# A change to a kernel

A Trainium2 kernel in raw Bass. Each change is traced through the code before it is run; then its result is given, and at the end why.

## The inputs

From the reference program:

~~~python
D_MODEL = 1024
BATCH = 1
SEQ = 1024
DEPTH = 1
ATTN_HEAD_DIM = 64
ATTN_HEADS_PER_GROUP = 4
ATTN_GROUPS = ((128, 1), (512, 4), (2048, 16))
N_ATTN_GROUPS = 3
ATTN_HEADS = ATTN_HEADS_PER_GROUP * N_ATTN_GROUPS
ATTN_WIDTH = ATTN_HEADS * ATTN_HEAD_DIM
ATTN_OUT_WIDTH = ATTN_HEADS_PER_GROUP * ATTN_HEAD_DIM
ATTN_BLOCK = 128
DN_HEADS = 4
DN_HEAD_DIM = 128
DN_WIDTH = DN_HEADS * DN_HEAD_DIM
DN_CONV = 4
DN_CHUNK = 64
D_FF = 2816
FFN_CONV = 3
NORM_EPS = 1e-6
IN_SIZES = (ATTN_WIDTH, ATTN_WIDTH, ATTN_WIDTH,
            3 * DN_WIDTH,
            DN_HEADS, DN_HEADS,
            DN_WIDTH,
            D_MODEL, D_MODEL)
IN_WIDTH = sum(IN_SIZES)
kernel_name = "hybrid_dilated_attn_gated_deltanet_convglu"
_drawn_inputs = setup_inputs
def setup_inputs(seed: int = 0) -> dict:
    key = jax.random.key(seed)
    ks = jax.random.split(key, 20)
    f32 = jnp.float32
    def nrm(k, shape, scale):
        return jax.random.normal(k, shape, f32) * scale
    dt = jnp.exp(jax.random.uniform(ks[5], (DEPTH, DN_HEADS), f32)
                 * (jnp.log(0.1) - jnp.log(0.001)) + jnp.log(0.001))
    return {
        "x": nrm(ks[0], (BATCH, SEQ, D_MODEL), 1.0),
        "norm1_w": 1.0 + nrm(ks[1], (DEPTH, D_MODEL), 0.02),
        "w_in": nrm(ks[2], (DEPTH, D_MODEL, IN_WIDTH), D_MODEL ** -0.5),
        "dn_conv_w": nrm(ks[3], (DEPTH, DN_CONV, 3 * DN_WIDTH), DN_CONV ** -0.5),
        "dn_a_log": jnp.log(jax.random.uniform(ks[4], (DEPTH, DN_HEADS), f32, 1.0, 16.0)),
        "dn_dt_bias": dt + jnp.log(-jnp.expm1(-dt)),
        "dn_onorm_w": 1.0 + nrm(ks[6], (DEPTH, DN_HEAD_DIM), 0.02),
        "w_pa": nrm(ks[7], (DEPTH, ATTN_OUT_WIDTH, D_MODEL), ATTN_OUT_WIDTH ** -0.5),
        "w_pb": nrm(ks[8], (DEPTH, DN_WIDTH, D_MODEL), DN_WIDTH ** -0.5),
        "w_o": nrm(ks[9], (DEPTH, D_MODEL, D_MODEL), D_MODEL ** -0.5),
        "norm2_w": 1.0 + nrm(ks[10], (DEPTH, D_MODEL), 0.02),
        "w_up": nrm(ks[11], (DEPTH, D_MODEL, 2 * D_FF), D_MODEL ** -0.5),
        "ffn_conv_w": nrm(ks[12], (DEPTH, FFN_CONV, 2 * D_FF), FFN_CONV ** -0.5),
        "ffn_conv_b": nrm(ks[13], (DEPTH, 2 * D_FF), 0.01),
        "w_down": nrm(ks[14], (DEPTH, D_FF, D_MODEL), D_FF ** -0.5),
        "final_norm_w": 1.0 + nrm(ks[15], (D_MODEL,), 0.02),
    }
def setup_inputs(seed=0):
    import zlib
    import numpy as np
    out = dict(_drawn_inputs(seed))
    spreads = {}
    factors = {'norm1_w': 4.433,
     'dn_onorm_w': 7.956,
     'norm2_w': 13.966,
     'ffn_conv_b': 27.247,
     'final_norm_w': 8.183}
    for name, (base, spread) in spreads.items():
        noise = np.random.default_rng([zlib.crc32(name.encode()), seed]).standard_normal(out[name].shape)
        drawn = base * np.exp(spread * noise) if base else spread * noise
        out[name] = __import__('jax').numpy.asarray(drawn.astype(out[name].dtype))
    for name, factor in factors.items():
        out[name] = (out[name] * factor).astype(out[name].dtype)
    return out
~~~

## The kernel

This version passes the check below. Parts that the changes do not touch are left out, as marked.

~~~python
from contextlib import ExitStack
import concourse.bass as bass
from concourse import mybir
F32 = mybir.dt.float32
F32R = mybir.dt.float32r
ALU = mybir.AluOpType
ACT = mybir.ActivationFunctionType
AX = mybir.AxisListType.X
P = 128
S = 1024
D = 1024
NT = S // P
KT = D // P
HALF = 512
EPS = 1e-6
# ... lines 16 to 24 left out
NH = 4
# ... lines 26 to 33 left out
FT = FF // P
# ... lines 35 to 40 left out
OL_AT, OH_AT, PRAW_AT, LAST_ROW_AT = 158880, 183456, 208288, 224672
# ... lines 42 to 51 left out
        for kind, col in (("q", COL_Q), ("k", COL_K), ("v", COL_V)):
# ... lines 53 to 71 left out
OFF_PE = ("nv", "load", "ml", "sv0", "sv1", "sv2", "ts", "tl", "ex")
# ... lines 73 to 75 left out
def mixer_schedule(jobs):
    dn = dn_stages()
    items = [("w", 0)]
    ready = []
    units = att_units()
    combine = {}
    free_slot = 0
# ... lines 83 to 88 stand in the diff
            if n and k == 2:
                pk, pt, _ = jobs[n - 1]
# ... lines 91 to 114 left out
            if n == len(jobs) - 1 and k == 4:
                items += [("gload", 0), ("gload", 1)]
            slot = n * KT + k
            if kind == "gate" and t == 0 and k == 0:
# ... lines 119 to 124 stand in the diff
                        start = (n + 1 + i // 2 * 2) * KT
                        combine.setdefault(start, []).append(("cmbA", i))
# ... lines 127 to 133 stand in the diff
                    items.append(("dn",) + dn.pop(0))
                while dn and dn[0][0] in OFF_PE:
                    items.append(("dn",) + dn.pop(0))
# ... lines 137 to 139 left out
def count(seq):
    return {key: n + 1 for n, key in enumerate(seq)}
def build(nc, x, norm1_w, w_in, dn_conv_w, dn_a_log, dn_dt_bias, dn_onorm_w, w_pa, w_pb, w_o,
# ... lines 143 to 145 left out
    w_in2, w_pa2, w_pb2, w_o2, w_up2, w_dn2 = w_in[0], w_pa[0], w_pb[0], w_o[0], w_up[0], w_down[0]
    conv_d = nc.dram_tensor("conv_d", [4 * NH, P, S], F32, kind="Internal").ap()
    og_d = nc.dram_tensor("og_d", [NG, S, AH * OC], F32, kind="Internal").ap()
    ob_d = nc.dram_tensor("ob_d", [NH, P, S], F32, kind="Internal").ap()
# ... lines 150 to 155 stand in the diff
        top.enter_context(nc.allow_non_contiguous_dma(reason="a few small parameter rows"))
        def sem(name):
            return top.enter_context(nc.semaphore(name))
        def psum(name, cols=HALF):
            return top.enter_context(nc.psum_tensor(name, [P, cols], F32))
        def sb(ctx, name, shape, dt=F32):
            return ctx.enter_context(nc.sbuf_tensor(name, shape, dt))
        acc = [psum("acc0", S), psum("acc1", S)]
        bank_ab = psum("bank_ab", S)
        bank_a, bank_b = bank_ab[:, 0:HALF], bank_ab[:, HALF:S]
        att_ps = psum("att_ps", S)
        every = [acc[0][:, 0:HALF], acc[0][:, HALF:S], acc[1][:, 0:HALF], acc[1][:, HALF:S],
                 bank_a[:, :], bank_b[:, :], att_ps[:, 0:HALF], att_ps[:, HALF:S]]
        ident = sb(top, "ident", [P, P])
        ones = sb(top, "ones", [P, P])
        prm = sb(top, "prm", [P, PT_COLS])
        small = sb(top, "small", [P, 32])
        xh_at = nc.sbuf_base
        xh = sb(top, "xh", [P, KT, S], F32R)
        xl_at = nc.sbuf_base
        xl = sb(top, "xl", [P, KT, S], F32R)
        ring = (sb(top, "w_raw", [P, 2, KT, P]), sb(top, "w_high", [P, 2, KT, P], F32R),
                sb(top, "w_low", [P, 2, KT, P], F32R))
# ... lines 179 to 181 left out
        ups = UpRoom(nc, sem, xh, xh_at, xl, xl_at, ring, u_ring[0], nc.sbuf_base)
        mixed, places, ready = mixer(nc, sem, sb, acc, bank_ab, att_ps, ident, ones, prm, small, xh, xl, xd,
              norm1_w, norm2_w, dn_conv_w, ffn_conv_w, ffn_conv_b, w_in2, dn_a_log, dn_dt_bias, dn_onorm_w, conv_d, og_d, ob_d, gate_d, m_d, t_d,
# ... lines 185 to 191 stand in the diff
        KB = 1024
        half = KT // 2
# ... lines 194 to 199 stand in the diff
        self.tiny_at = base + 48 * KB
        assert self.tiny_at + 32 <= ol_at
# ... lines 202 to 204 left out
        rows = [at("u_x03", [P, 4, KT, P], praw_at), at("u_x45", [P, 2, KT, P], oh_at + 8 * KB),
                at("u_x67", [P, 2, KT, P], ol_at + 8 * KB)]
        self.rows = [rows[0][:, st] for st in range(4)] + [rows[1 + j][:, st] for j in range(2) for st in range(2)]
        self.first_rows = [rows[0][:, 2 * j:2 * j + 2] for j in range(2)]
        self.second_rows = [rows[1][:], rows[2][:]]
        raw, wh, wl = ring
        self.raw_at = base - 3 * 8 * KB
        self.raw = [at("u_raw_even", [P, 2, KT, P], ol_at + 8 * KB), raw]
        sums_at = [oh_at + 20 * KB, oh_at + 22 * KB, last_row_at, last_row_at + 2 * KB]
        self.sums = [at(f"u_s{n + 1}", [P, half, P], sums_at[n]) for n in range(4)]
        self.low_room = [at(f"f_w_low{n}", [P, HALF], sums_at[n], F32R) for n in range(4)]
# ... lines 216 to 220 left out
        self.cv = at("u_conv", [P, 2, S], oh_at + 8 * KB)
        self.gh2 = at("f_gh", [P, 2, S], praw_at, F32R)
        self.gl2 = at("f_gl", [P, 2, S], praw_at + 8 * KB, F32R)
# ... lines 224 to 230 stand in the diff
        def t(n):
            return self.th[n][:], self.tl[n][:]
        b00, b10, b11 = block(lo, slice(0, HALF)), block(hi, slice(0, HALF)), block(hi, slice(HALF, S))
        self.moving = [b00, t(2), t(3), t(1), b10, b11, t(4)]
        self.s_full, self.s_high, self.s_low = sem("u_t_full"), sem("u_t_high"), sem("u_t_low")
        self.s_raw = s_raw
        self.s_sum, self.s_vhi, self.s_vlo = sem("u_sums"), sem("u_own_high"), sem("u_own_low")
        self.s_acc = sem("u_acc_done")
    def source(self, t, q):
        raw, half = self.raw[t % 2], KT // 2
        return [raw[:, 0, 0:half], self.sums[1][:], self.sums[2][:], self.sums[0][:], raw[:, 0, half:KT],
                self.sums[3][:], raw[:, 1, half:KT]][q]
    def load(self, sp, t, w_up2):
        for j in range(2):
            load_columns(sp, self.raw[t % 2][:, j], w_up2[:, t * P + j * FF:(t + 1) * P + j * FF], self.s_raw[t % 2])
# ... lines 246 to 248 left out
        raw, half = self.raw[t % 2], KT // 2
# ... lines 250 to 267 left out
        summed = {1: 2, 2: 3, 3: 1, 5: 4}
# ... lines 269 to 285 left out
    ss, ms, rstd, mhalf = small[:, 0:8], small[:, 8:16], small[:, 16:24], small[:, 24:32]
    raw, wh, wl = ring
# ... lines 288 to 292 left out
    s_sq, s_ms, s_rstd, s_xn = sem("n_squares"), sem("n_mean_square"), sem("n_rstd"), sem("n_scaled")
    s_tr, s_hi, s_lo, s_prm, s_prt = (sem("n_transposed"), sem("n_high"), sem("n_low"),
                                      sem("n_params_ready"), sem("n_params_transposed"))
    rows = 2 * FT
# ... lines 297 to 322 left out
        def square(i):
            act.wait_ge(s_x[i], 16)
            if i:
                act.wait_ge(s_sq, i)
            nc.scalar.activation(junk, xs[i], ACT.Square, accum_out=ss[:, i:i + 1]).then_inc(s_sq, 1)
# ... lines 328 to 356 left out
        def mean_square(i):
            dve.wait_ge(s_sq, i + 1)
            nc.vector.tensor_scalar(ms[:, i:i + 1], ss[:, i:i + 1], 1.0 / D, EPS, ALU.mult,
                                    ALU.add).then_inc(s_ms, 1)
# ... lines 361 to 445 left out
    items = mixer_schedule(jobs)
# ... lines 447 to 451 left out
    dn = [it[1:] for it in items if it[0] == "dn" and it[1] not in OFF_PE]
# ... lines 453 to 470 left out
    raw, wh, wl = ring
# ... lines 472 to 474 left out
    s_acc, s_taken = sem("m_acc_done"), sem("m_acc_taken")
# ... lines 476 to 494 left out
    s_gst = [sem("m_gate_stored0"), sem("m_gate_stored1")]
# ... lines 496 to 599 left out
        def slot(h):
            return 2 * (h % 2) + h // 2
# ... lines 602 to 1309 left out
    mixed = (x_sync, x_scalar, x_gpsimd, x_vector, x_tensor)
    assert (ol_at, oh_at, praw_at, rows_at[-1]) == (OL_AT, OH_AT, PRAW_AT, LAST_ROW_AT)
    places = (rows_at, y_at, praw_at, gates, oh, ol)
    ready = (s_taken, s_attk, att_no[("cmbT", NT - 1)], s_obl, len(ob_no), s_gst, s_co, s_gate)
    return mixed, places, ready
def merge_and_project(nc, sem, acc, every, ident, small, prm, xh, xl, w_pa2, w_pb2, w_o2, places, ready,
                      gate_d, xd, h_d, w_up2, ring, g_ring, u_ring, ups):
    ss, ms, rstd, mhalf = small[:, 0:8], small[:, 8:16], small[:, 16:24], small[:, 24:32]
# ... lines 1318 to 1322 left out
    raw, wh, wl = ring
# ... lines 1324 to 1327 left out
    s_y1, s_t, s_y2, s_yh, s_yl = (sem("g_first_term"), sem("g_second_term"), sem("g_y_ready"), sem("g_y_high"),
                                   sem("g_y_low"))
    s_praw = [sem(f"p_w_loaded{j}") for j in range(KT // PAIR)]
    s_phi, s_plo, s_x = sem("p_w_high"), sem("p_w_low"), sem("p_x_loaded")
    s_k, s_bank, s_mm, s_h = sem("p_k_done"), sem("p_bank_done"), sem("p_product"), sem("p_h_added")
    s_sq, s_ms, s_rstd, s_xn = sem("p_squares"), sem("p_mean_square"), sem("p_rstd"), sem("p_scaled")
# ... lines 1334 to 1342 left out
    xn, junk = [gates[:, 0, 0, :], gates[:, 1, 1, :]], gates[:, 0, 1, :]
    xf = ups.rows
    t2 = [[every[6], every[7]], [every[0], every[1]], [every[2], every[3]], [every[0], every[1]],
          [every[2], every[3]], [every[0], every[1]], [every[4], every[5]], [every[6], every[7]]]
    acc_a, acc_b = acc[1], acc[0]
    def slot(m):
        return (NJ + m) % 2
    def m_sync(sp):
        def load(m):
            sp.wait_ge(s_wlo, m - 1)
            load_branch_columns(sp, raw[:, slot(m)], m, w_pa2, w_pb2, s_raw[slot(m)])
            sp.wait_ge(x_gst[m % 2], 16 * ((KT + m) // 2 + 1))
            sp.wait_ge(s_y2, m - 1)
            sp.dma_start(gates[:, m % 2], gate_d.rearrange("(j m) p c -> m p j c", j=2)[m]
                         ).then_inc(s_gate[m % 2], 16)
# ... lines 1358 to 1372 left out
        for st in range(NT):
# ... lines 1374 to 1379 left out
        for st in range(NT):
# ... lines 1381 to 1386 left out
        def split(m):
            act.wait_ge(s_raw[slot(m)], 32 * (m // 2 + 1))
            act.wait_ge(s_pb, m - 1)
            nc.scalar.activation(wh[:, slot(m), 0:NW], raw[:, slot(m), 0:NW], ACT.Copy).then_inc(s_whi, 1)
# ... lines 1391 to 1414 left out
        for st in range(NT + 1):
# ... lines 1416 to 1452 left out
        for st in range(NT + 1):
# ... lines 1454 to 1484 left out
        def add(half, st):
            cols = slice(half * HALF, (half + 1) * HALF)
            nc.vector.tensor_tensor(h[st][:, cols], h[st][:, cols], every[st], ALU.add).then_inc(s_h, 1)
# ... lines 1488 to 1494 left out
        for st in range(NT):
            dve.wait_ge(s_bank, st + 1)
            add(0, st)
        for st in range(NT):
# ... lines 1499 to 1510 left out
        half = KT // 2
        def by_tile(n, j):
            return ups.tf[n][:].rearrange("p k (s c) -> p s k c", c=P)[:, 2 * j:2 * j + 2]
        def combine(n, first, second):
            for j in range(2):
                nc.vector.tensor_tensor(by_tile(n, j), first(j), second(j), ALU.subtract).then_inc(ups.s_full, 1)
# ... lines 1517 to 1589 left out
        for st in range(NT):
# ... lines 1591 to 1604 left out
    def first_half(pe, j):
        pe.wait_ge(u_wlo, j + 1)
        if j == 0:
            pe.wait_ge(s_lo, NT // 2)
        for k in range(KT):
# ... lines 1610 to 1616 stand in the diff
    s_acc = ups.s_acc
    s_prod, s_one, s_mix = sem("u_product_done"), sem("u_first_copied"), sem("u_mixed")
# ... lines 1619 to 1681 stand in the diff
        @block.sync
        def _(sp):
            x_sync(sp)
            m_sync(sp)
# ... lines 1686 to 1702 stand in the diff
            for t in range(1, FT):
# ... lines 1704 to 1733 stand in the diff
            x_scalar(act)
            m_scalar(act)
            def tap0(t, j):
                if t == 0:
                    act.wait_ge(s_acc, j + 1)
                    act.wait_ge(ups.s_full, 8)
                else:
                    act.wait_ge(s_mix, NP * t if j else NP * t - 1)
                    act.wait_ge(s_glu, t)
                w = PT_FFN + (FCONV - 1) * 2 * FT + j * FT + t
                b = PT_BIAS + j * FT + t
                nc.scalar.activation(cv[:, j, :], banks(t)[j][:], ACT.Identity, bias=prm[:, b:b + 1],
                                     scale=prm[:, w:w + 1]).then_inc(s_tap0, 1)
            def silu(t):
                act.wait_ge(s_taken, 2 * t + 1)
                nc.scalar.activation(cv[:, 0, :], cv[:, 0, :], ACT.Silu).then_inc(s_silu, 1)
# ... lines 1750 to 1785 stand in the diff
                tap0(t - 1, 1)
# ... lines 1787 to 1792 left out
                silu(t - 1)
                for q in range(1, 6):
# ... lines 1795 to 1816 stand in the diff
            x_gpsimd(pool)
            m_gpsimd(pool)
            for t in range(1, FT):
# ... lines 1820 to 1822 left out
                if t < LAST:
# ... lines 1824 to 1839 stand in the diff
                                        ALU.pow).then_inc(s_rstd, 1)
        @block.vector
        def _(dve):
            x_vector(dve)
            m_vector(dve)
            def taps(t, j):
                dve.wait_ge(s_tap0, 2 * t + 1 + j)
                for tap in (1, 2):
                    w = PT_FFN + (FCONV - 1 - tap) * 2 * FT + j * FT + t
                    ins = nc.vector.scalar_tensor_tensor(cv[:, j, tap:S], banks(t)[j][:, 0:S - tap], prm[:, w:w + 1],
                                                         cv[:, j, tap:S], ALU.mult, ALU.add)
                    if tap == 1:
                        ins.then_inc(s_tap, 1)
                        dve.wait_ge(s_tap, 2 * t + 1 + j)
                    else:
                        ins.then_inc(s_taken, 1)
            def gated(t):
                dve.wait_ge(s_taken, 2 * t + 2)
                dve.wait_ge(s_silu, t + 1)
                if t:
                    dve.wait_ge(s_gst, 16 * t)
                nc.vector.tensor_tensor(ups.glu, halves(cv[:, 0, :]), halves(cv[:, 1, :]), ALU.mult).then_inc(s_glu, 1)
            def mix(t, n):
                gate, value = banks(t)
                a, b, d, x = gate[:, 0:HALF], gate[:, HALF:S], value[:, 0:HALF], value[:, HALF:S]
                dve.wait_ge(s_prod, NP * (t - 1) + (2, 3, 4, 4, 5, 6, 7)[n])
                if n == 0:
                    dve.wait_ge(s_one, t)
                if n not in (0, 4):
                    dve.wait_ge(s_mix, NP * (t - 1) + {1: 1, 2: 1, 3: 2, 5: 3, 6: 2}[n])
# ... lines 1870 to 1892 stand in the diff
                taps(t - 1, 0)
                if t == 1:
                    mix(t, 0)
                taps(t - 1, 1)
# ... lines 1897 to 1928 stand in the diff
            x_tensor(pe)
            m_tensor(pe)
            def whole_turn():
                for j in range(2):
                    pe.wait_ge(s_wlo, j + 1)
                    for k in range(KT):
                        mm = product3(nc, acc[j], wh[:, j, k, :], wl[:, j, k, :], xh[:, k, :], xl[:, k, :],
                                      HALVES[1:2], k == 0, k == KT - 1)
                    mm.then_inc(s_acc, 1)
            def turn(t):
                gate, value = banks(t)
                a, b, d, x = gate[:, 0:HALF], gate[:, HALF:S], value[:, 0:HALF], value[:, HALF:S]
                for q, to in enumerate((a, d, b, x, a, b, d)):
# ... lines 1942 to 1948 left out
                    if q == 4:
                        pe.wait_ge(s_one, t)
                    if q == 5:
                        pe.wait_ge(s_mix, NP * (t - 1) + 2)
                    if q == 6:
                        pe.wait_ge(s_mix, NP * (t - 1) + 1)
                    high, low = ups.moving[q]
                    for k in range(KT // 2):
                        for j, (w, x) in enumerate(((ups.vh[q], high), (ups.vh[q], low), (ups.vl[q], high))):
# ... lines 1958 to 2001 stand in the diff
        "norm2_w", "w_up", "ffn_conv_w", "ffn_conv_b", "w_down", "final_norm_w"]
def kernel(**inputs):
# ... lines 2004 to 2009 left out
    for name in _INS:
        a = _np.ascontiguousarray(inputs[name])
        arrays[f"in_{name}_dram"] = a
        args.append(nc.dram_tensor(f"in_{name}_dram", a.shape, _mybir.dt.from_np(a.dtype), kind="ExternalInput").ap())
    for i, (shape, dtype) in enumerate(_OUTS):
        dt = _mybir.dt.from_np(_np.dtype(dtype))
        args.append(nc.dram_tensor(f"out_{i}_dram", shape, dt, kind="ExternalOutput").ap())
# ... lines 2017 to 2019 left out
~~~

## The check

Each version is built for the chip and then run in the instruction-level simulator with its race detector on. The run must end, and the outputs must be finite and agree with the reference within bounds. A version can fail by a data race, a semaphore race, a deadlock, NaN or inf, wrong values, a read of memory that it has not written, or a refusal by the build. The simulator fills memory that was never written with NaN and refuses most reads of bytes that still belong to an earlier tile.

## Change 1, to the kernel above

~~~diff
--- before.py
+++ after.py
@@ -83,6 +83,8 @@
     GAP = {"a_qk": 3, "a_pT": 2, "a_pv": 1}
     for n, (kind, t, _) in enumerate(jobs):
         for k in range(KT):
+            beside = bool(ready)
+            placed = False
             items.append(("mm", n, k))
             if k == 0:
                 items.append(("w", n + 1))
@@ -119,6 +121,7 @@
                 free_slot = max(free_slot, slot + 3)
             if slot >= free_slot and ready:
                 items.append(ready.pop(0))
+                placed = True
                 free_slot = slot + GAP[items[-1][0]]
                 if items[-1] == ("a_pv", units[-1]):
                     for i in range(NT):
@@ -127,7 +130,7 @@
                         combine[start + (9 if i % 2 else 4)] = [("cmb", i)]
                         combine[start + (12 if i % 2 else 7)] = [("cmbT", i)]
             items += combine.pop(slot, [])
-            if n > 1 + 3 * NH and dn and k % 2 == 1:
+            if n > 1 + 3 * NH and dn and (placed if beside else k % 2 == 1):
                 if dn[0][0] == "rest":
                     dn.pop(0)
                 else:
@@ -150,6 +153,7 @@
     gate_d = nc.dram_tensor("gate_d", [2 * KT, P, S], F32, kind="Internal").ap()
     h_d = nc.dram_tensor("h_d", [S, D], F32, kind="Internal").ap()
     glu_d = nc.dram_tensor("glu_d", [FT, P, S], F32, kind="Internal").ap()
+    gsum_d = nc.dram_tensor("gsum_d", [FT, P, HALF], F32, kind="Internal").ap()
     m_d = nc.dram_tensor("m_d", [NT, NBLK, NH, BASE, BASE], F32, kind="Internal").ap()
     t_d = nc.dram_tensor("t_d", [NT, NBLK, NH, 2, BASE, BASE], F32, kind="Internal").ap()
     with ExitStack() as top:
@@ -185,7 +189,7 @@
               w_pa2, w_pb2, ring, m_ring, g_ring)
         merged, merged_banks = merge_and_project(nc, sem, acc, every, ident, small, prm, xh, xl, w_pa2, w_pb2, w_o2, places, ready,
                                    gate_d, xd, h_d, w_up2, ring, g_ring, u_ring, ups)
-        ffn(nc, sem, sb, mixed, merged, merged_banks, acc, bank_ab, att_ps, every, prm, small, xh, xl, w_up2, w_dn2, h_d, glu_d, final_norm_w,
+        ffn(nc, sem, sb, mixed, merged, merged_banks, acc, bank_ab, att_ps, every, prm, small, xh, xl, w_up2, w_dn2, h_d, glu_d, gsum_d, final_norm_w,
             outd, ring, u_ring, xl_at, ups)
 class UpRoom:
     def __init__(self, nc, sem, xh, xh_at, xl, xl_at, ring, s_raw, base):
@@ -194,6 +198,7 @@
         def at(name, shape, offset, dt=F32):
             return nc.alloc_sbuf_tensor_at(name, shape, dt, offset=offset)
         self.t_at = base
+        self.xh_at = xh_at
         places = {1: (base, base + 8 * KB), 2: (base + 16 * KB, base + 24 * KB), 4: (base + 32 * KB, base + 40 * KB)}
         ol_at, oh_at, praw_at, last_row_at = OL_AT, OH_AT, PRAW_AT, LAST_ROW_AT
         places[3] = (ol_at, ol_at + 16 * KB)
@@ -224,7 +229,8 @@
         free_low = at("u_free_low", [P, 4, S], xl_at)
         free_high = at("u_free_high", [P, 4, S], xh_at)
         self.one, self.two, self.three, self.four = (free_low[:, k, HALF:S] for k in range(4))
-        self.glu, self.first_glu = free_high[:, 0:2, HALF:S], free_high[:, 2:4, HALF:S]
+        self.glu = free_high[:, 0:2, HALF:S]
+        self.gsum, self.gback = free_high[:, 2, HALF:S], free_high[:, 3, HALF:S]
         lo, hi = slice(0, half), slice(half, KT)
         def block(ks, cols):
             return xh[:, ks, cols], xl[:, ks, cols]
@@ -1610,7 +1616,7 @@
             product3(nc, acc[j], wh[:, j, k, :], wl[:, j, k, :], xh[:, k, :], xl[:, k, :], HALVES[0:1],
                      k == 0, k == KT - 1)
     return (m_sync, m_scalar, m_gpsimd, m_vector, m_tensor), s_f
-def ffn(nc, sem, sb, mixed, merged, merged_banks, acc, bank_ab, att_ps, every, prm, small, xh, xl, w_up2, w_dn2, h_d, glu_d, final_norm_w,
+def ffn(nc, sem, sb, mixed, merged, merged_banks, acc, bank_ab, att_ps, every, prm, small, xh, xl, w_up2, w_dn2, h_d, glu_d, gsum_d, final_norm_w,
         outd, ring, u_ring, xl_at, ups):
     raw, wh, wl = ring
     s_raw, s_whi, s_wlo = u_ring
@@ -1619,63 +1625,77 @@
     s_tap0, s_tap, s_taken = sem("u_tap0"), sem("u_tap1"), sem("u_acc_taken")
     s_silu, s_glu, s_gst = sem("u_silu"), sem("u_glu"), sem("u_glu_stored")
     NHALF = D // HALF
-    GROUP = 4
-    BODY = FT - GROUP
     LAST = FT - 1
     NP = 7
-    tail = [(1, kk) for kk in range(BODY, FT)]
-    lead = [(1, kk) for kk in range(BODY - GROUP, BODY)]
-    prep = [(0, kk) for kk in range(FT)] + [(1, kk) for kk in range(BODY - GROUP)]
-    for pair in zip(lead, tail):
-        prep += pair
-    pos = count(prep)
-    s_draw = [sem(f"f_w_loaded{j}") for j in range(4)]
-    s_dhi, s_dlo = sem("f_w_high"), sem("f_w_low")
-    s_gh, s_gl = sem("f_glu_high"), sem("f_glu_low")
+    KH = FT // 2
+    NTH = NT // 2
+    TAIL = 3
+    RING = 4
+    NS = NP * KH
+    steps = [(p, kk) for p in range(NP) for kk in range(KH)]
+    glu_summed, w_summed = (3, 5), (0, 1, 2, 6)
+    summed = [(w, p, kk) for p, kk in steps for w, ps in (("glu", glu_summed), ("w", w_summed)) if p in ps]
+    ahead = RING + 4
+    sum_no = count([("turn", t) for t in range(LAST)] + summed[0:ahead] + [("turn", LAST)] + summed[ahead:])
+    adds = []
+    for p, to in enumerate(("00", "u/01", "u/10/11", "01 11", "00", "01", "10")):
+        for i in range(NTH):
+            for name in to.replace(" ", "/").split("/"):
+                adds.append((p, i, name))
+    add_no = count(adds)
+    s_draw = [sem(f"f_loaded{j}") for j in range(RING)]
+    s_high, s_low = sem("f_high"), sem("f_low")
+    s_comb, s_sst, s_sback = sem("f_combined"), sem("f_glu_sum_stored"), sem("f_glu_sum_back")
     s_k, s_bank, s_sum = sem("f_k_done"), sem("f_bank_done"), sem("f_summed")
     s_h, s_fw = sem("f_h_loaded"), sem("f_norm_loaded")
     s_sq, s_ms, s_rstd = sem("f_squares"), sem("f_mean_square"), sem("f_rstd")
     s_first, s_y, s_y2, s_out = sem("f_first_weighted"), sem("f_scaled_first"), sem("f_scaled_second"), sem("f_out_stored")
     ss, ms, rstd, mhalf = small[:, 0:8], small[:, 8:16], small[:, 16:24], small[:, 24:32]
     KB = 1024
-    cv, gh2, gl2 = ups.cv, ups.gh2, ups.gl2
+    cv = ups.cv
     ss0 = nc.alloc_sbuf_tensor_at("f_ss0", [P, 8], F32, offset=ups.tiny_at)
-    tail_w = nc.alloc_sbuf_tensor_at("f_tail_w", [P, GROUP, 2, HALF], F32R, offset=ups.t_at)
-    glu_ring = nc.alloc_sbuf_tensor_at("f_glu_raw", [P, 4, NHALF, HALF], F32, offset=ups.t_at + 16 * KB)
-    fw = nc.alloc_sbuf_tensor_at("f_fw", [P, NHALF, HALF], F32, offset=ups.t_at + 32 * KB)
-    junk = nc.alloc_sbuf_tensor_at("f_junk", [P, HALF], F32, offset=ups.t_at + 36 * KB)
-    high_room = nc.alloc_sbuf_tensor_at("f_w_high", [P, 4, HALF], F32R, offset=ups.raw_at)
+    g_high, g_low = (room.rearrange("p a (b c) -> p (a b) c", c=HALF) for room in (ups.gh2[:], ups.gl2[:]))
+    w_high = nc.alloc_sbuf_tensor_at("f_w_high", [P, RING, HALF], F32R, offset=ups.raw_at)
+    room = nc.alloc_sbuf_tensor_at("f_raw", [P, RING, 3, HALF], F32, offset=OL_AT)
+    t1 = nc.alloc_sbuf_tensor_at("f_t1", [P, KH, HALF], F32, offset=ups.t_at + 16 * KB)
+    t2 = nc.alloc_sbuf_tensor_at("f_t2", [P, KH, HALF], F32, offset=ups.xh_at)
+    running = nc.alloc_sbuf_tensor_at("f_running", [P, NTH, HALF], F32, offset=ups.xh_at + 2 * KH * KB)
+    fw = nc.alloc_sbuf_tensor_at("f_fw", [P, NHALF, HALF], F32, offset=ups.raw_at + 8 * KB)
+    junk = nc.alloc_sbuf_tensor_at("f_junk", [P, HALF], F32, offset=ups.raw_at + 12 * KB)
     rows_of_h = nc.alloc_sbuf_tensor_at("f_h", [P, NT, NHALF, HALF], F32, offset=xl_at)
     h = [rows_of_h[:, st] for st in range(NT)]
     def banks(t):
         return (bank_ab, att_ps) if t % 2 else (acc[0], acc[1])
-    def quarter(t, s):
-        return t[:, s // 2, 4 * (s % 2):4 * (s % 2) + 4, :].rearrange("p a c -> p (a c)")
-    def draw(p):
-        return quarter(ups.raw[0], (p - 1) % 4)
-    def dhi(half, kk):
-        if (half, kk) in tail:
-            return tail_w[:, kk - BODY, 0, :]
-        return high_room[:, (half * FT + kk) % 4, :]
-    def dlo(half, kk):
-        if (half, kk) in tail:
-            return tail_w[:, kk - BODY, 1, :]
-        return ups.low_room[(half * FT + kk) % 4][:]
-    def graw(p):
-        return ups.first_glu if p == 1 else glu_ring[:, (p - 2) % 4]
-    def loaded(eng, p):
-        eng.wait_ge(s_draw[(p - 1) % 4], 32 * ((p - 1) // 4 + 1))
-    def gh(half, kk):
-        return xh[:, 2 * (kk - BODY), :] if (half, kk) in tail else gh2[:, (half * FT + kk) % 2, :]
-    def gl(half, kk):
-        return xh[:, 2 * (kk - BODY) + 1, :] if (half, kk) in tail else gl2[:, (half * FT + kk) % 2, :]
+    def row_banks(p):
+        return every[NTH:NT] if p % 2 else every[0:NTH]
+    def result(i, name):
+        if name == "u":
+            return running[:, i, :]
+        return h[NTH * int(name[0]) + i][:, int(name[1]), :]
+    def early(st):
+        return 0 if st < NTH else 1
+    early_end = [add_no[4, st, "00"] if st < NTH else add_no[3, st - NTH, "11"] for st in range(NT)]
+    late_end = [add_no[5, st, "01"] if st < NTH else add_no[6, st - NTH, "10"] for st in range(NT)]
+    squares = [(0, st) for st in (4, 5, 6, 7, 0, 1, 2, 3)] + [(1, st) for st in range(NT)]
+    square_no = count(squares)
+    def slot(n):
+        return room[:, n % RING]
+    loads = [3 if p == 5 else 2 for p, _ in steps]
+    def loaded(eng, n):
+        eng.wait_ge(s_draw[n % RING], 16 * sum(loads[n % RING:n + 1:RING]))
+    def glu_raw(n):
+        return slot(n)[:, 0, :]
+    def w_raw(n):
+        p, kk = steps[n]
+        return t2[:, kk, :] if p == 1 else t1[:, kk, :] if p == 3 else slot(n)[:, 1, :]
     def halves(ap):
         return ap.rearrange("p (a c) -> p a c", a=NHALF)
     def wait_used(eng, n):
-        if n == FT - 1:
-            eng.wait_ge(s_bank, NT)
+        p, kk = steps[n]
+        if kk == KH - 1:
+            eng.wait_ge(s_bank, NTH * (p + 1))
         else:
-            eng.wait_ge(s_k, n + 1 if n < FT else n)
+            eng.wait_ge(s_k, p * (KH - 1) + kk + 1)
     x_sync, x_scalar, x_gpsimd, x_vector, x_tensor = mixed
     m_sync, m_scalar, m_gpsimd, m_vector, m_tensor = merged
     with nc.Block() as block:
@@ -1686,17 +1706,38 @@
             def store_glu(t):
                 sp.wait_ge(s_glu, t + 1)
                 sp.dma_start(halves(glu_d[t]), ups.glu).then_inc(s_gst, 16)
-            def load(p):
-                half, kk = prep[p - 1]
-                if p > 4:
-                    sp.wait_ge(s_dlo, p - 4)
-                sp.dma_start(draw(p), w_dn2[kk * P:(kk + 1) * P, half * HALF:(half + 1) * HALF]
-                             ).then_inc(s_draw[(p - 1) % 4], 16)
-                if half == 0:
-                    sp.wait_ge(s_gst, 16 * (kk + 1))
-                if p > 5:
-                    sp.wait_ge(s_gl, p - 4)
-                sp.dma_start(graw(p), halves(glu_d[kk])).then_inc(s_draw[(p - 1) % 4], 16)
+            def store_sum(t):
+                sp.wait_ge(s_comb, sum_no["turn", t])
+                sp.dma_start(gsum_d[t], ups.gsum).then_inc(s_sst, 16)
+            def load_back(t):
+                sp.wait_ge(s_sst, 16 * (t - KH + 1))
+                sp.wait_ge(s_comb, t)
+                sp.dma_start(ups.gback, gsum_d[t - KH]).then_inc(s_sback, 16)
+            def load(n):
+                p, kk = steps[n]
+                if n >= RING:
+                    sp.wait_ge(s_low, 2 * (n - RING + 1))
+                first, second = slice(0, HALF), slice(HALF, S)
+                tile = kk + KH if p in (4, 5, 6) else kk
+                done = s_draw[n % RING]
+                if p in (1, 2):
+                    t = kk + KH if p == 1 else kk
+                    sp.wait_ge(s_sst, 16 * (t + 1))
+                    sp.dma_start(glu_raw(n), gsum_d[t]).then_inc(done, 16)
+                else:
+                    sp.wait_ge(s_gst, 16 * (tile + 1))
+                    sp.dma_start(glu_raw(n), glu_d[tile][:, second if p in (3, 6) else first]).then_inc(done, 16)
+                if p == 3:
+                    sp.wait_ge(s_gst, 16 * FT)
+                    sp.dma_start(slot(n)[:, 1, :], glu_d[kk + KH][:, second]).then_inc(done, 16)
+                    return
+                if p == 5:
+                    sp.dma_start(slot(n)[:, 2, :], gsum_d[kk + KH]).then_inc(done, 16)
+                r = (kk if p in (0, 2) else kk + KH) * P
+                if p == 0:
+                    sp.dma_start(slot(n)[:, 1:3, :], halves(w_dn2[r:r + P, :])).then_inc(done, 16)
+                else:
+                    sp.dma_start(slot(n)[:, 1, :], w_dn2[r:r + P, second if p in (1, 5) else first]).then_inc(done, 16)
             sp.wait_ge(ups.s_full, 8)
             sp.wait_ge(ups.s_vlo, 1)
             ups.load(sp, 2, w_up2)
@@ -1704,30 +1745,32 @@
                 sp.wait_ge(ups.s_vlo, NP * t)
                 if t + 2 < FT:
                     ups.load(sp, t + 2, w_up2)
-                if t == LAST - 1:
-                    load(1)
                 store_glu(t - 1)
-            sp.wait_ge(s_prod, NP * (LAST - 1) + 2)
-            for p in range(2, 5):
-                load(p)
-            store_glu(LAST)
-            for p in range(5, len(prep) + 1):
-                load(p)
-                if p == 5:
+                store_sum(t - 1)
+                if t >= KH:
+                    load_back(t)
+            sp.wait_ge(s_prod, NP * (LAST - 1) + 3)
+            for n in range(NS):
+                if n == 2 * RING:
+                    store_glu(LAST)
+                    store_sum(LAST)
+                load(n)
+                if n == 2 * RING:
                     sp.wait_ge(s_prod, NP * LAST)
                     sp.wait_ge(s_mix, NP * LAST)
-                if p < 5 + NT:
-                    st = p - 5
+                if 2 * RING <= n < 2 * RING + NT:
+                    st = n - 2 * RING
                     sp.dma_start(h[st], halves(h_d[st * P:(st + 1) * P, :])).then_inc(s_h, 16)
-                if p == 5 + NT:
+                if n == 2 * RING + NT:
                     sp.dma_start(fw[:], final_norm_w.rearrange("(a c) -> a c", a=NHALF).unsqueeze(0)
                                  .to_broadcast([P, NHALF, HALF])).then_inc(s_fw, 16)
             for st in range(NT):
                 rows = halves(outd[st * P:(st + 1) * P, :])
+                e = early(st)
                 sp.wait_ge(s_y2, st + 1)
-                sp.dma_start(rows[:, 1, :], h[st][:, 1, :]).then_inc(s_out, 16)
+                sp.dma_start(rows[:, 1 - e, :], h[st][:, 1 - e, :]).then_inc(s_out, 16)
                 sp.wait_ge(s_y, st + 1)
-                sp.dma_start(rows[:, 0, :], h[st][:, 0, :]).then_inc(s_out, 16)
+                sp.dma_start(rows[:, e, :], h[st][:, e, :]).then_inc(s_out, 16)
             sp.wait_ge(s_out, 32 * NT)
         @block.scalar
         def _(act):
@@ -1750,36 +1793,34 @@
             def first_copy(t):
                 act.wait_ge(s_prod, NP * (t - 1) + 1)
                 nc.scalar.activation(ups.one, banks(t)[0][:, 0:HALF], ACT.Copy).then_inc(s_one, 1)
-            def glu_high(p):
-                half, kk = prep[p - 1]
-                n = half * FT + kk
-                loaded(act, p)
-                if (half, kk) not in tail and n >= 2:
-                    wait_used(act, n - 2)
-                if prep[p - 1] == tail[0]:
+            def split(n):
+                p, kk = steps[n]
+                loaded(act, n)
+                if n >= RING:
+                    wait_used(act, n - RING)
+                else:
+                    act.wait_ge(ups.s_vlo, NP * LAST)
+                for what, to, src in (("w", w_high[:, n % RING, :], w_raw(n)), ("glu", g_high[:, n % RING, :], glu_raw(n))):
+                    if (what, p, kk) in sum_no and not (what == "w" and p == 0):
+                        act.wait_ge(s_comb, sum_no[what, p, kk])
+                    nc.scalar.activation(to, src, ACT.Copy).then_inc(s_high, 1)
+            def square(late, st):
+                act.wait_ge(s_sum, (late_end if late else early_end)[st])
+                if square_no[late, st] > 1:
+                    act.wait_ge(s_sq, square_no[late, st] - 1)
+                half = 1 - early(st) if late else early(st)
+                to = ss if late else ss0
+                nc.scalar.activation(junk[:], h[st][:, half, :], ACT.Square, accum_out=to[:, st:st + 1]).then_inc(s_sq, 1)
+            def keep(i):
+                act.wait_ge(s_sum, add_no[0, i, "00"])
+                if i == 0:
                     act.wait_ge(s_prod, NP * LAST)
-                    act.wait_ge(s_gst, 16 * FT)
-                nc.scalar.activation(halves(gh(half, kk)), graw(p), ACT.Copy).then_inc(s_gh, 1)
-            def down_high(p):
-                half, kk = prep[p - 1]
-                n = half * FT + kk
-                loaded(act, p)
-                if (half, kk) not in tail:
-                    if n >= 4:
-                        wait_used(act, n - 4)
-                    else:
-                        act.wait_ge(ups.s_vlo, NP * LAST)
-                nc.scalar.activation(dhi(half, kk), draw(p), ACT.Copy).then_inc(s_dhi, 1)
-            def square(half, st):
-                act.wait_ge(s_sum, half * NT + st + 1)
-                if half or st:
-                    act.wait_ge(s_sq, half * NT + st)
-                to = ss if half else ss0
-                nc.scalar.activation(junk[:], h[st][:, half, :], ACT.Square, accum_out=to[:, st:st + 1]).then_inc(s_sq, 1)
+                nc.scalar.activation(running[:, i, :], row_banks(0)[i], ACT.Copy).then_inc(s_one, 1)
             def scale_first(st):
                 act.wait_ge(s_rstd, st + 1)
-                act.wait_ge(s_first, st + 1)
-                nc.scalar.activation(h[st][:, 0, :], h[st][:, 0, :], ACT.Copy,
+                act.wait_ge(s_first, square_no[0, st])
+                e = early(st)
+                nc.scalar.activation(h[st][:, e, :], h[st][:, e, :], ACT.Copy,
                                      scale=rstd[:, st:st + 1]).then_inc(s_y, 1)
             tap0(0, 0)
             for t in range(1, FT):
@@ -1795,22 +1836,33 @@
                     if t < LAST:
                         act.wait_ge(s_prod, NP * (t - 1) + q + 1)
                         ups.high(nc, act, t + 1, q)
-                if t == LAST:
-                    for p in (1, 2):
-                        down_high(p)
-                        glu_high(p)
-                tap0(t, 0)
-            tap0(LAST, 1)
-            silu(LAST)
-            for p in range(3, len(prep) + 1):
-                down_high(p)
-                glu_high(p)
-                if prep[p - 1][0] == 1 and 2 <= prep[p - 1][1] < 2 + NT:
-                    square(0, prep[p - 1][1] - 2)
-            for st in range(NT + 1):
+                if t < LAST:
+                    tap0(t, 0)
+            for n in range(NS):
+                p, kk = steps[n]
+                split(n)
+                if n == RING - 1:
+                    tap0(LAST, 0)
+                if n == RING:
+                    tap0(LAST, 1)
+                if n == RING + 1:
+                    silu(LAST)
+                i = kk - RING - 1
+                if 0 <= i < NTH:
+                    if p == 1:
+                        keep(i)
+                    if p == 4:
+                        square(0, NTH + i)
+                    if p == 5:
+                        square(0, i)
+                    if p == 6:
+                        square(1, i)
+            for st in range(NTH):
+                scale_first(st)
+            for st in range(NTH, NT + 1):
                 if st < NT:
                     square(1, st)
-                if st:
+                if st > NTH:
                     scale_first(st - 1)
         @block.gpsimd
         def _(pool):
@@ -1824,16 +1876,11 @@
                     ups.add_up(nc, pool, t + 1, (1, 2, 3, 4))
                     for q in range(6):
                         ups.low(nc, pool, t + 1, q)
-            for p in range(1, len(prep) + 1):
-                half, kk = prep[p - 1]
-                pool.wait_ge(s_gh, p)
-                nc.gpsimd.tensor_tensor(halves(gl(half, kk)), graw(p), halves(gh(half, kk)).bitcast(F32),
-                                        ALU.subtract).then_inc(s_gl, 1)
-                if half == 1 and 6 <= kk < 6 + NT:
-                    st = kk - 6
-                    pool.wait_ge(s_fw, 16)
-                    pool.wait_ge(s_sq, st + 1)
-                    nc.gpsimd.tensor_tensor(h[st][:, 0, :], h[st][:, 0, :], fw[:, 0, :], ALU.mult).then_inc(s_first, 1)
+            pool.wait_ge(s_fw, 16)
+            for late, st in squares[0:NT]:
+                e = early(st)
+                pool.wait_ge(s_sq, square_no[late, st])
+                nc.gpsimd.tensor_tensor(h[st][:, e, :], h[st][:, e, :], fw[:, e, :], ALU.mult).then_inc(s_first, 1)
             for st in range(NT):
                 pool.wait_ge(s_ms, st + 2)
                 nc.gpsimd.tensor_tensor(rstd[:, st:st + 1], ms[:, st:st + 1], mhalf[:, 0:1],
@@ -1870,23 +1917,72 @@
                 to, full, part = [(ups.two, ups.one, d), (ups.three, ups.two, b), (ups.four, ups.two, x),
                                   (x, ups.three, x), (a, ups.one, a), (b, ups.four, b), (d, ups.three, d)][n]
                 nc.vector.tensor_tensor(to, full, part, ALU.add).then_inc(s_mix, 1)
-            def down_low(p):
-                half, kk = prep[p - 1]
-                dve.wait_ge(s_dhi, p)
-                nc.vector.tensor_tensor(dlo(half, kk), draw(p), dhi(half, kk).bitcast(F32),
-                                        ALU.subtract).then_inc(s_dlo, 1)
-            def add(half, st):
-                dve.wait_ge(s_bank, half * NT + st + 1)
-                nc.vector.tensor_tensor(h[st][:, half, :], h[st][:, half, :], every[st], ALU.add
-                                        ).then_inc(s_sum, 1)
+            def glu_sum(t):
+                first, second = ups.glu[:, 0, :], ups.glu[:, 1, :]
+                dve.wait_ge(s_glu, t + 1)
+                if t:
+                    dve.wait_ge(s_sst, 16 * t)
+                if t < KH:
+                    nc.vector.tensor_tensor(ups.gsum, first, second, ALU.subtract).then_inc(s_comb, 1)
+                else:
+                    dve.wait_ge(s_sback, 16 * (t - KH + 1))
+                    nc.vector.tensor_tensor(ups.gsum, second, ups.gback, ALU.subtract).then_inc(s_comb, 1)
+            def combine(n):
+                p, kk = steps[n]
+                glu, w, more = (slot(n)[:, j, :] for j in range(3))
+                for what, to, x, y, op in {
+                        0: [("w", t1[:, kk, :], more, w, ALU.subtract)],
+                        1: [("w", t2[:, kk, :], w, t1[:, kk, :], ALU.subtract)],
+                        2: [("w", w, t2[:, kk, :], w, ALU.subtract)],
+                        3: [("glu", glu, glu, w, ALU.add)],
+                        5: [("glu", glu, glu, more, ALU.subtract)],
+                        6: [("w", w, w, t2[:, kk, :], ALU.subtract)]}.get(p, []):
+                    loaded(dve, n)
+                    if p == 0 and kk == KH - 3:
+                        dve.wait_ge(s_prod, NP * LAST)
+                    if p == 1:
+                        dve.wait_ge(s_comb, sum_no["w", 0, kk])
+                        if kk == 0:
+                            dve.wait_ge(s_gst, 16 * FT)
+                            dve.wait_ge(s_sst, 16 * FT)
+                    if p == 2:
+                        dve.wait_ge(s_comb, sum_no["w", 1, kk])
+                    nc.vector.tensor_tensor(to, x, y, op).then_inc(s_comb, 1)
+            def lows(n):
+                for j, (to, src, high) in enumerate(((ups.low_room[n % RING][:], w_raw(n), w_high[:, n % RING, :]),
+                                                     (g_low[:, n % RING, :], glu_raw(n), g_high[:, n % RING, :]))):
+                    dve.wait_ge(s_high, 2 * n + j + 1)
+                    nc.vector.tensor_tensor(to, src, high.bitcast(F32), ALU.subtract).then_inc(s_low, 1)
+            def prepare(n):
+                if n + 1 < NS:
+                    combine(n + 1)
+                lows(n)
+            def add(p, i):
+                dve.wait_ge(s_bank, NTH * p + i + 1)
+                if p == 1:
+                    dve.wait_ge(s_one, LAST + i + 1)
+                bank = row_banks(p)[i]
+                mine = [key[2] for key in adds if key[0:2] == (p, i)]
+                for name in mine:
+                    to = result(i, name)
+                    before = [add_no[key] for key in adds[0:add_no[p, i, name] - 1] if key[1:] == (i, name)]
+                    if before:
+                        dve.wait_ge(s_sum, before[-1])
+                    if name != "u" and "u" in mine:
+                        dve.wait_ge(s_sum, add_no[p, i, "u"])
+                        part = running[:, i, :]
+                    else:
+                        part = bank
+                    nc.vector.tensor_tensor(to, to, part, ALU.add).then_inc(s_sum, 1)
             def mean_square(st):
-                dve.wait_ge(s_sq, NT + st + 1)
+                dve.wait_ge(s_sq, square_no[1, st])
                 nc.vector.tensor_scalar(ms[:, st:st + 1], ss[:, st:st + 1], 1.0 / D, ss0[:, st:st + 1], ALU.mult,
                                         ALU.add).then_inc(s_ms, 1)
             def scale_second(st):
                 dve.wait_ge(s_rstd, st + 1)
-                nc.vector.scalar_tensor_tensor(h[st][:, 1, :], h[st][:, 1, :], rstd[:, st:st + 1], fw[:, 1, :], ALU.mult,
-                                               ALU.mult).then_inc(s_y2, 1)
+                late = 1 - early(st)
+                nc.vector.scalar_tensor_tensor(h[st][:, late, :], h[st][:, late, :], rstd[:, st:st + 1], fw[:, late, :],
+                                               ALU.mult, ALU.mult).then_inc(s_y2, 1)
             for t in range(1, FT):
                 if t > 1:
                     mix(t - 1, 6)
@@ -1897,32 +1993,49 @@
                 if t > 1:
                     mix(t, 0)
                 gated(t - 1)
-                for n in range(1, 6):
-                    mix(t, n)
-            for p in (1, 2):
-                down_low(p)
-            mix(LAST, 6)
-            taps(LAST, 0)
-            taps(LAST, 1)
-            gated(LAST)
-            early = pos[(1, 1)]
-            for p in range(3, early + 1):
-                down_low(p)
-            dve.wait_ge(s_h, 16 * NT)
-            for st in range(NT):
-                add(0, st)
-            for p in range(early + 1, len(prep) + 1):
-                down_low(p)
-            dve.wait_ge(s_sq, NT)
-            nc.vector.tensor_scalar(ss0[:], ss0[:], 1.0 / D, EPS, ALU.mult, ALU.add).then_inc(s_ms, 1)
-            dve.wait_ge(s_ms, 1)
-            dve.wait_ge(s_fw, 16)
-            for st in range(NT + 2):
+                if t < LAST:
+                    for n in range(1, 4):
+                        mix(t, n)
+                    glu_sum(t - 1)
+                    mix(t, 4)
+                    mix(t, 5)
+                else:
+                    glu_sum(t - 1)
+                    for n in range(1, 4):
+                        mix(t, n)
+            combine(0)
+            for n in range(NS):
+                p, kk = steps[n]
+                prepare(n)
+                if n < 3:
+                    mix(LAST, 4 + n)
+                if n == RING:
+                    taps(LAST, 0)
+                if n == RING + 1:
+                    taps(LAST, 1)
+                if n == ahead - 2:
+                    gated(LAST)
+                    glu_sum(LAST)
+                if p and RING <= kk < RING + NTH:
+                    if p == 1 and kk == RING:
+                        dve.wait_ge(s_h, 16 * NT)
+                    add(p - 1, kk - RING)
+                if p == NP - 1:
+                    if kk == KH - 2:
+                        dve.wait_ge(s_sq, NT)
+                        nc.vector.tensor_scalar(ss0[:], ss0[:], 1.0 / D, EPS, ALU.mult, ALU.add).then_inc(s_ms, 1)
+                        dve.wait_ge(s_ms, 1)
+                        dve.wait_ge(s_fw, 16)
+                        for st in range(NTH):
+                            mean_square(st)
+            for st in range(NTH):
+                scale_second(st)
+            for st in range(NTH, NT + 2):
                 if st < NT:
-                    add(1, st)
-                if 1 <= st <= NT:
+                    add(NP - 1, st - NTH)
+                if NTH < st <= NT:
                     mean_square(st - 1)
-                if st >= 2:
+                if st >= NTH + 2:
                     scale_second(st - 2)
         @block.tensor
         def _(pe):
@@ -1958,44 +2071,45 @@
                             mm = nc.tensor.matmul(to, w[:, k, :], x[:, k, :], start=k == 0 and j == 0,
                                                   stop=k == KT // 2 - 1 and j == 2)
                     mm.then_inc(s_prod, 1)
-            def down(half, kk, st):
-                rows = slice(st * P, (st + 1) * P)
-                a, b = gh(half, kk), gl(half, kk)
-                for n, (x, w) in enumerate(((a, dhi(half, kk)), (a, dlo(half, kk)), (b, dhi(half, kk)))):
-                    mm = nc.tensor.matmul(every[st], x[:, rows], w, start=kk == 0 and n == 0,
-                                          stop=kk == FT - 1 and n == 2)
+            def down(n, i):
+                p, kk = steps[n]
+                rows = slice(i * P, (i + 1) * P)
+                a, b = g_high[:, n % RING, :], g_low[:, n % RING, :]
+                c, d = w_high[:, n % RING, :], ups.low_room[n % RING][:]
+                for j, (x, w) in enumerate(((a, c), (a, d), (b, c))):
+                    mm = nc.tensor.matmul(row_banks(p)[i], x[:, rows], w, start=kk == 0 and j == 0,
+                                          stop=kk == KH - 1 and j == 2)
                 return mm
-            def ready(half, kk):
-                pe.wait_ge(s_gl, pos[(half, kk)])
-                pe.wait_ge(s_dlo, pos[(half, kk)])
+            def ready(n):
+                pe.wait_ge(s_low, 2 * n + 2)
+            def bank_free(p, i):
+                if p < 2:
+                    pe.wait_ge(s_taken, 2 * (LAST - 1 + p) + 1 + i // 2)
+                else:
+                    last = [n for key, n in add_no.items() if key[0:2] == (p - 2, i)]
+                    pe.wait_ge(s_sum, max(last))
+                    if p == 2:
+                        pe.wait_ge(s_one, LAST + i + 1)
             whole_turn()
             pe.wait_ge(merged_banks, 2 * NT)
             for t in range(1, FT):
                 turn(t)
-            pieces = [(kk, tiles) for tiles in ((0, 1, 2, 3), (4, 5), (6, 7)) for kk in (0, 1)]
-            for n, (kk, tiles) in enumerate(pieces):
-                ready(0, kk)
-                pe.wait_ge(s_taken, 2 * LAST + n // 2)
-                for st in tiles:
-                    mm = down(0, kk, st)
-                if n >= 4:
+            for n in range(NS - TAIL):
+                p, kk = steps[n]
+                ready(n)
+                for i in range(NTH):
+                    if kk == 0:
+                        bank_free(p, i)
+                    mm = down(n, i)
+                    if kk == KH - 1:
+                        mm.then_inc(s_bank, 1)
+                if kk < KH - 1:
                     mm.then_inc(s_k, 1)
-            for half in range(NHALF):
-                for kk in range(0 if half else 2, BODY if half else FT):
-                    ready(half, kk)
-                    for st in range(NT):
-                        if half and kk == 0:
-                            pe.wait_ge(s_sum, st + 1)
-                        mm = down(half, kk, st)
-                        if not half and kk == FT - 1:
-                            mm.then_inc(s_bank, 1)
-                    if half or kk < FT - 1:
-                        mm.then_inc(s_k, 1)
-            for _, kk in tail:
-                ready(1, kk)
-            for st in range(NT):
-                for _, kk in tail:
-                    mm = down(1, kk, st)
+            for i in range(NTH):
+                for n in range(NS - TAIL, NS):
+                    if i == 0:
+                        ready(n)
+                    mm = down(n, i)
                 mm.then_inc(s_bank, 1)
 _OUTS = [((1, S, D), "float32")]
 _INS = ["x", "norm1_w", "w_in", "dn_conv_w", "dn_a_log", "dn_dt_bias", "dn_onorm_w", "w_pa", "w_pb", "w_o",
~~~

### Trace

1. The hunks in order.
 - `mixer_schedule`: the condition that places a "dn" item.
 - `gsum_d`, a DRAM tensor [22,128,512], passed into `ffn`.
 - `UpRoom`: `xh_at` kept; `first_glu` becomes `gsum` and `gback`.
 - `ffn` setup: 77 steps (7 products of 11), new rooms, sems and tables.
 - Sync: `store_sum`, `load_back`, new `load`, output order.
 - Scalar: `split`, `keep`, `square`, `scale_first`. Pool: split lows removed.
 - Vector: `glu_sum`, `combine`, `lows`, `add`. Tensor: `down(n, i)`, `bank_free`, tail of 3.

2. Schedule. Does a "dn" item get lost or reordered? `dn.pop(0)` still takes items in order; only the slot moves. With `beside` true an item follows each `ready.pop(0)`; once `ready` is empty, `k % 2 == 1` returns. The printed tables come from `items`. The lines that close the schedule and the mixer bodies are left out, so this stays a residual risk.

3. Algebra. A = glu transposed, B = `w_dn2`. For t<11 `gsum` = A00-A10; for t>=11 it is second minus `gback` = A11-A00+A10.
 - p0: A00·B00, and t1 = B01-B00.
 - p1: S2·(B11-t1), with t2 kept.
 - p2: (A00-A10)·(t2-B00) = (A00-A10)·(B11-B01).
 - p3: (A10+A11)·t1.
 - p4: A01·B10.
 - p5: (A01-S2)·B11.
 - p6: A11·(B10-t2).
 The adds give 00=p0+p4, u=p0+p1 and 01=u+p3+p5. After p2, u+=p2, 10=u+p6 and 11=u+p3. This is Winograd's form with the sign of p6 absorbed. `load` picks `second` of w for p in (1,5), and p2 gets B00. Values agree.

4. Rooms.
 - `f_raw`: 4·3·2 KiB = 24576 bytes from 158880 ends at 183456 = `OH_AT`. It covers T3 (0-8, 16-24 KiB) and the even raw. T3 is `moving[2]`, read at q=2 of turn 21; sync waits `s_prod` 7·20+3. The even raw is closed by `ups.s_vlo` at 147.
 - `f_t1`: `t_at`+16 to +38 KiB covers T2 (q=1, done) and, from kk=8, T4 (q=6). `kk == KH - 3` is 8 and waits `s_prod` 147.
 - `f_t2`: `xh_at` to +22 KiB; `f_running` +22 to +30, within 32. The first t2 write waits `s_gst` and `s_sst` at 352, after the `s_prod` wait; `keep(0)` waits `s_prod` 147.
 - `w_high`, `fw`, `junk`: `raw_at`+0, +8, +12 KiB. `w_high` waits `s_vlo` 147; the `fw` load follows sync's product wait; junk comes at p4.
 - g rooms: 8 KiB each, the spans that old trips 0 and 1 filled, still after `s_vlo` 147.

5. `gsum` and `gback` in the turns. Can a store or a load be overtaken? `glu_sum(t)` waits `s_sst` 16t, so one store is in flight. `load_back(11)` waits `s_sst` 16 and `s_comb` 11, set by `glu_sum(10)`; `glu_sum(11)` waits `s_sback` 16. At the last, `load_back(21)` waits `s_comb` 21 and `glu_sum(21)` waits 176, eleven loads. Sync iteration 20 needs `glu_sum(19)`, which vector reaches after `mix(20,3)`; that needs load_back(19) from the earlier iteration. No cycle. `gsum` sits in xh[2, HALF:S], which only `whole_turn` reads, and it is first written after `s_taken` 2.

6. Numbering of `s_comb`. `combine(0)` plus `prepare(0..6)` make eight combines, 22 to 29; then `glu_sum(LAST)` at n=6 is 30. `sum_no` places turn 21 after `summed[0:8]`, also 30. Every later p in the list has exactly one combine, p4 none.

7. Start of the pipeline. Does it lock? Vector n=0 needs split(0), which waits loads and `s_vlo` only. Split(4) waits `s_k` 1, hence product step 0, whose banks (`every[0:4]`, turn 20) wait `s_taken` 41 and 42. tap0(21,0) comes after split(3), wants `s_mix` 146 from `mix(LAST,5)` at vector n=1; tap0(21,1) wants 147, from n=2. Vector `taps(21,0)` at n=4, `silu` at scalar n=5, `gated(21)` at n=6. Sync reaches `store_glu(LAST)` before load(8), and vector n=6 needs only load(7). Combine(8) then waits for products that need only mixes 1 and 2 of the turn. It moves.

8. Slot reuse. load(n) waits `s_low` 2(n-3), so both lows of n-4 are complete, with the scalar reads behind them through `s_high`. Vector is a strict FIFO by the Trainium skill's tensor engine page, and combine(n-4) precedes those lows. Load totals: slot sums use 2, or 3 for p5; p0 issues glu plus one double w, p3 two glu halves, p5 three. An in-place combine waits `loaded`, and `split` waits its `s_comb`. For p3 w is t1, already covered by p1's larger `s_comb` waits. High and low rooms of n-4 are freed by `wait_used`: n=72 gives `s_k` 60+7=67, which the body reaches; n=65 gives `s_bank` 24. The tail 74..76 occupies slots 2, 3, 0 and no later split needs them.

9. PSUM. p1 uses `every[4:8]`, waiting `s_taken` 43 and 44. p2 on bank i waits the add of (0,i) and `s_one` 21+i+1 from `keep(i)`. `keep(i)` waits that add, so scalar and vector do not touch one bank together. Later p wait the highest add of (p-2,i). The PSUM page's rule, guard by bank, is met. Each group uses `start` at kk=0, j=0 only, alone in its bank.

10. Running sums. add(1,i) waits `s_one`; "u" is followed by a wait on its own `s_sum` before 01, 10 or 11 reads it. Repeated results wait their prior number. That matters because the Trainium skill says the vector DRAIN does not make a same-engine read after write safe. The h rows load at sync n=8..15 after `s_mix` 147; vector waits `s_h` 128 at n=15, before load(16) is required.

11. Epilogue. Early halves: 11 done at add(3), 00 at add(4). Late: 01 at add(5), 10 at add(6). Scalar squares follow the order of `squares`; `mean_square(0..3)` at kk=9 wants `s_sq` 12, given by scalar at kk=8. `s_ms` is 1 and then st+2, matching pool. `s_first` follows `square_no`. Stores select halves e and 1-e after `s_y` and `s_y2`. Pool operands are all SBUF, legal.

12. Weighing. No printed line leaves an open access. The riskiest new access is t1's write into T4's bytes at kk=8, closed by `dve.wait_ge(s_prod, NP * LAST)`; next is `gback`, closed by `s_comb` and `s_sback`. What remains is the unseen mixer under its new order. The forecast is a pass.

Verdict before the run: it passes the check (chance of passing: 81 in 100).

### Result

The version passed the check. It also gave the right result on a Trainium2 chip.

## Why change 1 passed

A near version failed with a data race:

~~~text
PsumBankConflict: PSUM bank conflict (core 0): Activation READ(acc0) and the earlier DVE READ(acc0) both use PSUM bank 0, partitions 0-31, and nothing orders them: the earlier instruction is DVE instruction #1095 and engine Activation is only synchronized with DVE instructions through #1092.
Prior Instruction I-6566 : DVE TensorTensor wait:S[f_bank_done]>=1 out=[dt.float32@f_h_105_set:[[8192, 128], [1, 512]]] in=[dt.float32@f_h_105_set:[[8192, 128], [1, 512]], dt.float32@acc0_set:[[1024, 128], [1, 512]]] op=AluOpType.add  update:S[f_summed]++1
[cut]
~~~

From that version to this one:

~~~diff
--- before.py
+++ after.py
@@ -1813,5 +1813,5 @@
                 nc.scalar.activation(junk[:], h[st][:, half, :], ACT.Square, accum_out=to[:, st:st + 1]).then_inc(s_sq, 1)
             def keep(i):
-                act.wait_ge(s_bank, i + 1)
+                act.wait_ge(s_sum, add_no[0, i, "00"])
                 if i == 0:
                     act.wait_ge(s_prod, NP * LAST)
~~~

The easiest place to break is the evacuation of product 0. Each of its banks has two readers on two engines: `add(0, i)` on vector adds `row_banks(0)[i]` into h, and `keep(i)` on scalar copies the same bank into `running`. Both only read, yet the Trainium skill's PSUM page counts reads against reads as a collision when two engines touch one bank and quadrant.

The line that separates them is `act.wait_ge(s_sum, add_no[0, i, "00"])`. Since `add(0, i)` increments `s_sum` on completion, the copy starts only after the add has read the bank. `bank_free` then holds product 2 until both that add and `s_one` 21+i+1 have come, so the next writer meets neither reader.

The near version had `act.wait_ge(s_bank, i + 1)` there. That is the value `add` itself waits for: with p = 0, `NTH * p + i + 1` is i + 1. One matmul completion released both engines. Its message shows this: I-6566, a DVE add waiting `S[f_bank_done]>=1` with `acc0` and `f_h_105`, is `add(0, 0)`. The Activation read of `acc0` has no printed id and is likely `keep(0)`, which was synchronized with DVE only through #1092, not #1095.

The trace in hindsight. The forecast was right. Step 9 decided it: `keep(i)` waits for the add, and `bank_free` waits for both readers.

One step is false. Step 10 says vector waits `s_h` 128 "at n=15, before load(16) is required". `prepare(15)` runs first and calls `combine(16)`, whose `loaded(dve, 16)` needs load(16) before the `s_h` wait. No cycle results: load(16) waits `s_low` 26, reached by `lows(12)`, and sync issues the h loads at n=8..15, before it.

Step 12 ranked the T4 overlap as riskiest; the near run shows the shared bank of product 0 failing. Step 2 rested on left-out mixer lines; the pass, on the chip too, settles that doubt for this version.

To carry over. When a change lets a second engine read a PSUM bank and quadrant that another engine already reads, check that one reader is ordered after the other's completion, for example by a wait on its completion semaphore; both waiting for the matmul is not enough, and the next writer there must be ordered after both.
